# Two-layer trunk with differential attention, gated recurrence, dense and expert feed-forward

A Trainium2 kernel in Tile, and a series of changes to it. Each change is traced through the code, then its result is given.

The kernel streams its weights as [128, 2048] stripes from HBM through a ring of `raw` buffers, and `Weights` splits each stripe into a rounded `hi` on ScalarE and a remainder `lo` on VectorE. For streamed weights, outside the `few` form below, TensorE forms each product from three matmuls of high and low parts, accumulated in PSUM banks drawn from `pa`, `pb` and `pc`. Attention, norm and recurrence steps are queued in `Side` and are traced when `side.tick()`, called between matmuls, or `side.run()` reaches their position. The expert phase gathers the tokens of each expert and branches on the expert's count between a `many` and a `few` form. Tile supplies the semaphores and gives a slot to a new tile only after every accessor of the earlier tile in that slot.

## The inputs

The reference program's inputs, by name, type and shape:

~~~text
x: float32 [1, 256, 1024]
mem: float32 [1, 256, 1024]
a_norm_mix: float32 [1, 1024]
a_w_in: float32 [1, 1024, 2560]
a_lam_q1: float32 [1, 64]
a_lam_k1: float32 [1, 64]
a_lam_q2: float32 [1, 64]
a_lam_k2: float32 [1, 64]
a_subln: float32 [1, 128]
a_mem_norm: float32 [1, 1024]
a_w_mem_kv: float32 [1, 1024, 512]
a_w_out: float32 [1, 1024, 1024]
b_norm_mix: float32 [1, 1024]
b_w_in: float32 [1, 1024, 3328]
b_lb_logits: float32 [1, 768]
b_out_norm: float32 [1, 128]
b_mem_norm: float32 [1, 1024]
b_w_mem_kv: float32 [1, 1024, 512]
b_w_out: float32 [1, 1024, 1024]
dense_norm: float32 [1, 1024]
dense_w_gate_up: float32 [1, 1024, 5632]
dense_w_down: float32 [1, 2816, 1024]
moe_norm: float32 [1, 1024]
moe_router: float32 [1, 1024, 8]
moe_w_gate_up: float32 [1, 8, 1024, 7168]
moe_w_down: float32 [1, 8, 3584, 1024]
final_norm: float32 [1024]
~~~

## The kernel

This version passes the check below. Parts that the changes do not touch are left out, as marked.

~~~python
import math
from contextlib import ExitStack, contextmanager
import numpy as np
import concourse.bass as bass
import concourse.tile as tile
from concourse import mybir
from concourse._compat import with_exitstack
from concourse.engine_type import EngineType
F32 = mybir.dt.float32
F32R = mybir.dt.float32r
I32 = mybir.dt.int32
AF = mybir.ActivationFunctionType
ALU = mybir.AluOpType
AX = mybir.AxisListType
P = 128
D = 1024
S = 256
M = 256
KB = D // P
NH = 6
DW = 768
MH = 4
MD = 64
FFD = 2816
NE = 8
FFE = 3584
NJ = FFE // 512
CAP = 128
HALF = CAP // 2
EPS = 1e-6
LAM0 = 0.8 - 0.6 * float(np.exp(-0.3 * 0))
SLOPES = [float(np.float32(2.0 ** (-8.0 * (i + 1) / NH))) for i in range(NH)]
BIG = 1e32
TINY = 2.0 ** -63
TW = 2048
C_ID, C_UP, C_ONE, C_IOTA, C_END = 0, 128, 256, 384, 512
T_DIST, T_END = 0, 384
R_SUB, R_ON, R_LAM, R_END = 0, 128, 256, 512
G_A, G_AM, G_D, G_B, G_BM, G_MO, G_COLS = range(7)
RAW, RAW2, HL = 4, 5, 3
SB = 3
LINE = 64
NT = 10 + 4 + 4 + 33 + 13 + 4
def _consts():
# ... lines 45 to 58 left out
    for l in range(8):
# ... lines 60 to 69 left out
        if l < 7:
# ... lines 71 to 73 left out
            msk[:, 1, l] = near & (i[:, None] % (2 * b) >= b)
    return c, t, u.reshape(P, 9 * P), msk.reshape(P, 14 * 64)
def _kb(w, c0, n=256):
    return w[:, c0:c0 + n].reshape(KB, P, n).transpose(1, 0, 2)
def _stream(i):
    out = []
    def add(a):
        out.append(np.ascontiguousarray(a).reshape(P, TW))
    aw, bw = i["a_w_in"][0], i["b_w_in"][0]
    kv = [i["a_w_mem_kv"][0], i["b_w_mem_kv"][0]]
    for t in range(3):
        add(_kb(aw, 256 * t))
        add(_kb(aw, 768 + 256 * t))
    add(_kb(aw, 1536))
    add(_kb(aw, 2304))
    for t in range(2):
        add(_kb(kv[0], 256 * t))
    for c0 in (1792, 2048):
        add(_kb(aw, c0))
    for t in range(2):
        add(_kb(kv[1], 256 * t))
    for t in range(4):
        add(_kb(i["a_w_out"][0], 256 * t))
    gu, dn = i["dense_w_gate_up"][0], i["dense_w_down"][0]
    for f in range(FFD // 256):
        add(_kb(gu, 256 * f))
        add(_kb(gu, FFD + 256 * f))
        if f > 0:
            add(dn[256 * (f - 1):256 * f].reshape(2, P, D).transpose(1, 0, 2))
    add(dn[FFD - 256:].reshape(2, P, D).transpose(1, 0, 2))
    for c0 in (768, 1024, 1280, 2304, 2560, 2816, 3072, 0, 256, 512, 1536, 1792, 2048):
        add(_kb(bw, c0))
    for t in range(4):
        add(_kb(i["b_w_out"][0], 256 * t))
    gu, dn = i["moe_w_gate_up"][0], i["moe_w_down"][0]
    units = [(e, j) for e in range(NE) for j in range(NJ)]
    def down(e, j):
        for h in range(2):
            add(dn[e, 512 * j:512 * j + 512, 512 * h:512 * h + 512].reshape(4, P, 512).transpose(1, 0, 2))
    for e, j in units:
        for base in (0, FFE):
            for h in range(2):
                add(gu[e, 512 * h:512 * h + 512, base + 512 * j:base + 512 * j + 512].reshape(4, P, 512).transpose(1, 0, 2))
        down(e, j)
    return np.stack(out)
class Weights:
    def __init__(self, nc, wts, pool, order, queue, side=None):
        self.nc, self.wts, self.order, self.queue, self.side = nc, wts, order, queue, side
        self.pool, self.ring, self.turn = pool, [(pool, "raw", RAW)] * RAW, 0
        self.loads = self.splits = self.used = 0
        self.raw, self.ready, self.late = [], [], []
        self.limit = self.fine = len(order)
    def load(self, parts=1):
        if self.loads >= len(self.order):
            return
        pool, tag, bufs = self.ring[self.turn]
        self.turn = (self.turn + 1) % len(self.ring)
        raw = pool.tile([P, TW], F32, tag=tag, bufs=bufs, name="raw")
        w = TW // parts
        self.raw.append(raw)
        src = self.wts[self.order[self.loads]]
        self.loads += 1
        return [lambda c=c: self.queue.dma_start(raw[:, c:c + w], src[:, c:c + w]) for c in range(0, TW, w)]
    def extend(self, pool, tag, bufs=1, once=False):
        self.ring[self.turn:self.turn] = [(pool, tag, bufs)] * bufs
        at = self.turn
        for _ in range(bufs):
            self.issue()
        if once:
            del self.ring[at]
            self.turn = at % len(self.ring)
    def cut(self, n):
        return 1 if n < self.fine else 2 if n < len(self.order) - 1 else 4
    def issue(self):
        for dma in self.load(self.cut(self.loads)) or ():
            dma()
    def pieces(self, parts):
        while self.loads <= self.splits:
            self.issue()
        raw = self.raw.pop(0)
        hi = self.pool.tile([P, TW], F32R, tag="hi", bufs=HL, name="hi")
        lo = self.pool.tile([P, TW], F32R, tag="lo", bufs=HL, name="lo")
        self.splits += 1
        self.ready.append((hi, lo))
        w = TW // parts
        def first(c):
            self.nc.scalar.activation(hi[:, c:c + w], raw[:, c:c + w], AF.Copy)
        def rest(c):
            self.nc.vector.tensor_tensor(out=lo[:, c:c + w], in0=raw[:, c:c + w], in1=hi[:, c:c + w].bitcast(F32), op=ALU.subtract)
            if c + w == TW:
                self.issue()
        return [(lambda c=c: first(c), lambda c=c: rest(c)) for c in range(0, TW, w)]
    def split(self, parts=1):
        if self.splits >= len(self.order):
            return
        for first, rest in self.pieces(parts):
            first()
            if self.side is not None and parts == 1:
                self.late.append(rest)
                self.side.after(3, self.catch_up)
            else:
                rest()
    def catch_up(self):
        if self.late:
            self.late.pop(0)()
    def next(self, held=0):
        while self.splits < min(self.used - held + HL, self.limit):
            self.split(self.cut(self.splits))
        while len(self.late) >= self.splits - self.used > 0:
            self.catch_up()
        self.used += 1
        return self.ready.pop(0)
class Lined:
    def __init__(self, pool):
        self.pool = pool
    def tile(self, shape, dtype, **kw):
        n = int(np.prod(shape[1:]))
        if -(-n * 4 // 32) * 32 * kw.get("bufs", 1) % LINE == 0:
            return self.pool.tile(shape, dtype, **kw)
        t = self.pool.tile([P, -(-n * 4 // LINE) * LINE // 4], dtype, **kw)[:, :n]
        if len(shape) == 2:
            return t
        names = "abc"[:len(shape) - 1]
        return t.rearrange(f"p ({' '.join(names)}) -> p {' '.join(names)}", **dict(zip(names, shape[1:])))
class Side:
    def __init__(self):
        self.todo, self.n, self.at, self.base = [], 0, 0, 0
    def phase(self):
        self.base = self.at
    def add(self, pos, fn, *args):
        self.after(self.base + pos - self.at, fn, *args)
    def after(self, d, fn, *args):
        self.todo.append((self.at + d, self.n, fn, args))
        self.n += 1
    def tick(self):
        self.at += 1
        self.run(self.at)
    def run(self, upto=1 << 30):
        while self.todo:
            self.todo.sort(key=lambda x: x[:2])
            if self.todo[0][0] > upto:
                return
            _, _, fn, args = self.todo.pop(0)
            fn(*args)
@with_exitstack
def trunk(ctx, tc, xT_in, memT_in, wts, gcols, grows, rows, lbl, router, cst_in, tab_in, u_in, msk_in, out):
    nc = tc.nc
    V, A, T, G = nc.vector, nc.scalar, nc.tensor, nc.gpsimd
    @contextmanager
    def pool(name, side):
        with tc.tile_pool(name=name, bufs=1, side=side, reuse_waits="tile") as p:
            yield Lined(p)
# ... lines 226 to 228 left out
    ps = ctx.enter_context(tc.tile_pool(name="ps", bufs=1, space=bass.MemoryType.PSUM))
    ctx.enter_context(tc.manual_schedule())
    def pa():
        return ps.tile([P, 512], F32, tag="a", bufs=3, name="pa")
    def pb():
        return ps.tile([P, 512], F32, tag="b", bufs=2, name="pb")
    def pc():
        return ps.tile([P, 512], F32, tag="c", bufs=3, name="pc")
    side = Side()
    W = Weights(nc, wts, wp, list(range(NT + NE * NJ * 6)), nc.sync, side)
# ... lines 239 to 245 left out
    W.order[NT:] = moe_order
    def mm3(o, sh, sl, mh, ml, first, last):
        T.matmul(o, lhsT=sh, rhs=mh, start=first, stop=False)
        T.matmul(o, lhsT=sh, rhs=ml, start=False, stop=False)
        T.matmul(o, lhsT=sl, rhs=mh, start=False, stop=last)
    def split(hi, lo, src):
        A.activation(hi, src, AF.Copy)
        V.tensor_tensor(out=lo, in0=src, in1=hi.bitcast(F32), op=ALU.subtract)
    def v2(o):
        return o.rearrange("p (a b) -> p a b", a=2)
    def rstd_of(ss, n, width):
        m = main.tile([P, 4], F32, name="meansq", bufs=4)
        r = main.tile([P, 4], F32, name="rstd", bufs=8)
        V.tensor_scalar(m[:, :width], ss, 1.0 / n, EPS, op0=ALU.mult, op1=ALU.add)
        G.tensor_tensor(out=r[:, :width], in0=m[:, :width], in1=nhalf[:, :width], op=ALU.pow)
        return r
    def scaled_blocks(hi, lo, xT, gi, ks):
        for k in ks:
            gk = gc[:, gi * KB + k:gi * KB + k + 1]
            A.activation(hi[:, k], xT[:, k], AF.Copy, scale=gk)
            V.scalar_tensor_tensor(lo[:, k], xT[:, k], gk, hi[:, k].bitcast(F32), op0=ALU.mult, op1=ALU.subtract)
    class Norm:
        def __init__(self):
            self.sq = {}
        def square(self, xT, ks):
            n = ks[0] // 2
            self.sq[n] = t1.tile([P, 2, S], F32, name="sq", bufs=3)
            A.activation(self.sq[n], xT[:, ks[0]:ks[0] + 2], AF.Square)
        def sum(self, ks):
            n = ks[0] // 2
            if n:
                V.tensor_tensor(out=self.sq[n], in0=self.sq[n], in1=self.sq[n - 1], op=ALU.add)
# ... lines 278 to 283 left out
        def rsqrt(self):
            self.r = rstd_of(self.o[:, 0:2], D, 2)
        def diag(self):
            self.dg = t1.tile([P, 2, P], F32, name="dg")
            for i in range(2):
                V.tensor_scalar(self.dg[:, i], ident, self.r[:, i:i + 1], None, op0=ALU.mult)
        def spread(self):
            o = pc()
            T.matmul(o[:, :S], lhsT=cst[:, C_ONE:C_ONE + P], rhs=self.dg.rearrange("p a b -> p (a b)"), start=True, stop=True)
            self.row = t1.tile([P, S], F32, name="row", bufs=2)
            A.activation(self.row, o[:, :S], AF.Copy)
        def blocks(self, at, xT, ks):
            side.after(at, self.square, xT, ks)
            side.after(at + 2, self.sum, ks)
        def plan(self, at, diag=5, spread=7):
            for d, fn in ((0, self.reduce), (2, self.rsqrt), (diag, self.diag), (spread, self.spread)):
                side.after(at + d, fn)
    def hilo():
        return (main.tile([P, KB, S], F32R, tag="hh", name="hh"), main.tile([P, KB, S], F32R, tag="hl", name="hl"))
    ALLK = tuple(range(KB))
    def group(o, act, w, tok, b, ks, first, last):
        hh, hl = act
        wh, wl = w
        for n, k in enumerate(ks):
            if tok:
                c = slice(b * P, b * P + P)
                mm3(o[:, b], hh[:, k, c], hl[:, k, c], wh[:, k], wl[:, k], first and n == 0, last and n == len(ks) - 1)
            else:
                c = slice(b * P, b * P + P)
                mm3(o[:, b], wh[:, k, c], wl[:, k, c], hh[:, k], hl[:, k], first and n == 0, last and n == len(ks) - 1)
            if n % 2:
                side.tick()
    def taken(held=0):
        return tuple(t.rearrange("p (k n) -> p k n", k=KB) for t in W.next(held))
    def product(act, tok):
        w = taken()
        o = v2(pa())
        for b in range(2):
            group(o, act, w, tok, b, ALLK, True, True)
        return o
    def products_staged(act, tok, stages, n):
        ws = [taken(m) for m in range(n)]
        os = [v2(pa()) for _ in range(n)]
        for m, ks in enumerate(stages):
            for o, w in zip(os, ws):
                for b in range(2):
                    group(o, act, w, tok, b, ks, m == 0 and b == 0, m == len(stages) - 1 and b == 1)
        return os
    def times_row(dst, o, row):
        V.tensor_tensor(out=dst, in0=o, in1=row.unsqueeze(1).to_broadcast([P, 2, S]), op=ALU.mult)
    def times_col(dst, o, r):
        for i in range(2):
            A.activation(dst[:, i], o[:, i], AF.Copy, scale=r[:, i:i + 1])
    def transposed(hi, lo, m, k2):
        o = pc()
        for k in range(2):
# ... lines 340 to 344 left out
    class Softmax:
        def maxima(self, pl, s, srcs, scale):
            self.pl, self.s, self.srcs, self.scale = pl, s, srcs, scale
            self.mx = pl.tile([P, 4], F32, name="mx", bufs=3)
# ... lines 349 to 353 left out
        def exps(self):
            self.r = self.pl.tile([P, 4], F32, name="sm", bufs=4)
# ... lines 356 to 361 left out
        def invert(self):
            V.reciprocal(out=self.r, in_=self.r)
    class MemAttention(Softmax):
        def __init__(self, pl, nb, banks, i, mixed):
            self.pl, self.nb, self.banks, self.i, self.mixed, self.pT, self.om = pl, nb, banks, i, mixed, {}, {}
        def scores(self, qm, km):
# ... lines 368 to 374 left out
        def maximum(self):
            s = self.pl.tile([P, MH, M], F32, tag="s", bufs=self.nb, name="sm_s")
            self.maxima(self.pl, s, [v2(self.o[0]), v2(self.o[1])], MD ** -0.5)
        def turn(self, hh):
# ... lines 379 to 383 left out
            self.pT[hh] = t1.tile([P, 4, P], F32, tag="sq", name="pT", bufs=3)
            A.activation(self.pT[hh].rearrange("p a b -> p (a b)"), pt, AF.Copy)
        def values(self, hh, vm):
            om = pc()
            for h2 in range(2):
                h = h2 * 2 + hh
                for m in range(2):
                    T.matmul(om[:, h2 * MD:(h2 + 1) * MD], lhsT=self.pT[hh][:, h2 * 2 + m], rhs=vm[:, m, h * MD:(h + 1) * MD],
                             start=m == 0, stop=m == 1)
            self.om[hh] = om
# ... lines 394 to 397 left out
        def plan(self, at, qm, km, vm):
            side.add(at, self.scores, qm, km)
            side.add(at + 0, self.maximum)
            side.add(at + 5, self.exps)
            side.add(at + 9, self.invert)
            for hh in range(2):
                side.add(at + 9 + 2 * hh, self.turn, hh)
                side.add(at + 12 + 2 * hh, self.values, hh, vm)
                side.add(at + 13 + 2 * hh, self.scaled, hh)
    ctx.enter_context(pool("edge", "right")).pool.tile([P, 8], F32, name="edge")
# ... lines 408 to 410 left out
    gc = keep.tile([P, G_COLS * KB], F32, name="gc")
    xT = main.tile([P, KB, S], F32, tag="xT", name="xT")
    cst = keep.tile([P, C_END], F32, name="cst")
    rw = t1.tile([P, R_END], F32, name="rw")
    ident = cst[:, C_ID:C_ID + P]
    few = keep.tile([P, 16], F32, name="few")
# ... lines 417 to 420 left out
    memT = keep.tile([P, KB, S], F32, tag="x", name="memT")
    nc.sync.dma_start(gc, gcols)
    with pool("ta", "right") as ta:
        tab = ta.tile([P, T_END], F32, name="tab")
# ... lines 425 to 445 left out
        lg = t1.tile([P, NH], F32, name="lg")
        nc.sync.dma_start(lg, lbl)
        wr = keep.tile([P, KB, NE], F32, name="wr")
        nc.sync.dma_start(wr, router)
        lam = ta.tile([P, 4], F32, name="lam")
        lb = t1.tile([P, 3, NH], F32, name="lb")
        sub = ta.tile([P, P], F32, name="sub")
        qT = ta.tile([P, 6, S], F32, name="qT")
        kT = ta.tile([P, 6, S], F32, name="kT")
        vt = ta.tile([P, 2, DW], F32, name="vt")
        qm = ta.tile([P, 2, S], F32, name="qm")
        mixed = mp.tile([P, 2, D], F32, tag="mixed", name="mixed")
        def scalars():
            ljunk = ta.tile([P, 64], F32, name="ljunk")
# ... lines 460 to 466 left out
        def gained():
            V.tensor_tensor(out=wr, in0=wr, in1=gc[:, G_MO * KB:(G_MO + 1) * KB].unsqueeze(2).to_broadcast([P, KB, NE]), op=ALU.mult)
# ... lines 469 to 475 left out
        class DiffAttention(Softmax):
            def __init__(self, t, i):
                self.t, self.i, self.nk = t, i, P * (i + 1)
# ... lines 479 to 487 left out
            def biased(self):
                t, i, nk = self.t, self.i, self.nk
                tb = tab[:, 0:128] if i == 0 else tab[:, 128:384]
                s = ta.tile([P, 4, S], F32, tag="s", bufs=SB, name="s")[:, :, :nk]
# ... lines 492 to 496 left out
            def combine(self):
                s, r = self.s, self.r
                self.invert()
                rl = ta.tile([P, 4], F32, name="rl", bufs=2)
# ... lines 501 to 505 left out
            def turn(self):
# ... lines 507 to 512 left out
                self.aT = ta.tile([P, 2 * i + 2, P], F32, name=f"aT{i}", bufs=3)
                A.activation(self.aT, pt[:, :2 * nk].rearrange("p (a b) -> p a b", a=2 * i + 2), AF.Copy)
            def values(self):
                t, i = self.t, self.i
                o = pc()
                for h in range(2):
                    c = (2 * t + h) * P
                    for k in range(i + 1):
                        T.matmul(o[:, h * P:(h + 1) * P], lhsT=self.aT[:, h * (i + 1) + k], rhs=vt[:, k, c:c + P],
                                 start=k == 0, stop=k == i)
                self.ov = ta.tile([P, 2 * P], F32, name="ov", bufs=3)
                A.activation(self.ov, o[:, :2 * P], AF.Copy)
                self.ss = ta.tile([P, 2], F32, name="ss2", bufs=3)
                junk = ta.tile([P, P], F32, name="junk")
                for h in range(2):
                    A.activation(junk, self.ov[:, h * P:(h + 1) * P], AF.Square, accum_out=self.ss[:, h:h + 1])
            def rms(self):
                self.r2 = rstd_of(self.ss, P, 2)
# ... lines 531 to 535 left out
            def plan(self, p, v):
                i = self.i
                for pos, fn in ((p, self.scores), (p + 2, self.biased), (p + (5, 7)[i], self.exps),
                                (p + (9, 11)[i], self.combine),
                                (p + (12, 16)[i], self.turn), (v, self.values),
                                (v + 3, self.rms), (v + 6, self.norm)):
                    side.add(pos, fn)
        ma = [None, None]
        kmv = [[kp.tile([P, 2, M], F32, name=f"{c}{n}") for c in ("km", "vm")] for n, kp in ((0, ta), (1, t1))]
        def mem_scaled(n, ks):
            if ma[n] is None:
                ma[n] = ta.tile([P, KB, S], F32R, name="mh"), ta.tile([P, KB, S], F32R, name="ml")
            scaled_blocks(*ma[n], memT, (G_AM, G_BM)[n], ks)
# ... lines 549 to 564 left out
        for n in range(6):
            times_row((qT, kT)[n % 2][:, n // 2 * 2:n // 2 * 2 + 2], os[n] if n < 3 else product(act, False), nx.row)
        def mem_kv(n):
            times_row(kmv[n][0], product(ma[n], False), nm.row)
            times_col(kmv[n][1], product(ma[n], True), nm.r)
        def values(t):
            times_col(vt[:, :, t * 256:(t + 1) * 256], product(act, True), nx.r)
        values(0)
        times_row(qm, product(act, False), nx.row)
        mem_kv(0)
        values(1)
        values(2)
        oact = hilo()
        for k2, p0 in ((0, 97), (1, 102), (3, 107), (2, 109)):
            side.add(p0, transposed, *oact, mixed, k2)
        mem_kv(1)
        side.run()
    with pool("td", "right") as td:
        nd = Norm()
        act = (td.tile([P, KB, S], F32R, name="dh"), td.tile([P, KB, S], F32R, name="dl"))
        def residual(t, o):
            ks = (2 * t, 2 * t + 1)
            V.tensor_tensor(out=xT[:, ks[0]:ks[0] + 2], in0=o, in1=xT[:, ks[0]:ks[0] + 2], op=ALU.add)
            scaled_blocks(*act, xT, G_D, ks)
            if t < 3:
                nd.blocks(1, xT, ks)
            else:
                nd.square(xT, ks)
                nd.sum(ks)
        os = products_staged(oact, False, ((0, 1, 2, 3), (6, 7), (4, 5)), 1)
        for t in range(4):
            residual(t, os[t] if t < 1 else product(oact, False))
        side.phase()
        nd.plan(9, 4, 6)
        def ff(first=False):
            sg = td.tile([P, 2, S], F32, name="sg", bufs=2)
            if first:
                og, ou = products_staged(act, False, ((0, 1, 2, 3, 4, 5), (6, 7)), 2)
                times_row(sg, og, nd.row)
                A.activation(sg, sg, AF.Silu)
            else:
                times_row(sg, product(act, False), nd.row)
                side.after(2, A.activation, sg, sg, AF.Silu)
                ou = product(act, False)
            up = td.tile([P, 2, S], F32, name="up", bufs=2)
            times_row(up, ou, nd.row)
            V.tensor_tensor(out=up, in0=up, in1=sg, op=ALU.mult)
            ah = td.tile([P, 2, S], F32R, name="ah", bufs=2)
            al = td.tile([P, 2, S], F32R, name="al", bufs=2)
            split(ah, al, up)
            return ah, al
        def ff_down(n, a):
            wh, wl = (t.rearrange("p (f n) -> p f n", f=2) for t in W.next())
            last = n == FFD // 256 - 1
            for c in range(KB):
                for f in range(2):
                    mm3(acc[c // 2][:, c % 2 * S:(c % 2 + 1) * S], wh[:, f, c * P:(c + 1) * P], wl[:, f, c * P:(c + 1) * P],
# ... lines 622 to 643 left out
    with pool("th", "left") as th:
        te = t1s.enter_context(pool("te", "right"))
        uc = te.tile([P, 9, P], F32R, name="uc")
        G.dma_start(uc, u_in.rearrange("p (l t) -> p l t", l=9))
        msk = th.tile([P, 2, 7, 64], I32, name="msk")
        nc.gpsimd.dma_start(msk, msk_in.rearrange("p (s l t) -> p s l t", s=2, l=7))
        sig = th.tile([P, NH, S], F32, tag="sg", name="sig")
        kT = th.tile([P, NH, S], F32, name="kT")
        qT = th.tile([P, NH, S], F32, name="qT")
        qm = te.tile([P, 2, S], F32, name="qm")
        fh = te.tile([P, 2, NH, P], F32R, name="fh")
        fl = te.tile([P, 2, NH, P], F32R, name="fl")
        def forget(t, o):
            fz = th.tile([P, 2, S], F32, tag="att", name="fz", bufs=2)
            times_row(fz, o, nb.row)
            sl = slice(2 * t, 2 * t + 2)
            def gates():
                A.activation(sig[:, sl], fz, AF.Sigmoid)
                A.activation(kT[:, sl], fz, AF.Sigmoid, scale=-1.0)
            def keys():
                V.tensor_scalar(sig[:, sl], sig[:, sl], TINY, None, op0=ALU.max)
                for h in (2 * t, 2 * t + 1):
                    V.tensor_scalar(kT[:, h], kT[:, h], lb[:, 2, h:h + 1], None, op0=ALU.mult)
            side.after(2, gates)
            side.after(6, keys)
        def output_gate(t, o):
            for i in range(2):
                A.activation(gs[:, i, 2 * t:2 * t + 2].rearrange("p h t -> p (h t)"), o[:, i], AF.Sigmoid,
                             scale=nb.r[:, i:i + 1])
            def silu():
                for i in range(2):
                    sl = gs[:, i, 2 * t:2 * t + 2].rearrange("p h t -> p (h t)")
                    V.scalar_tensor_tensor(sl, o[:, i], nb.r[:, i:i + 1], sl, op0=ALU.mult, op1=ALU.mult)
                sl = gs[:, :, 2 * t:2 * t + 2].rearrange("p i h t -> p i h t")
                for i in range(2):
                    V.tensor_tensor(out=sl[:, i], in0=sl[:, i],
                                    in1=rw[:, R_ON:R_ON + P].unsqueeze(1).to_broadcast([P, 2, P]), op=ALU.mult)
            side.after(3, silu)
        def logs():
            for h in range(NH):
                A.activation(sig[:, h], sig[:, h], AF.Ln, bias=lb[:, 1, h:h + 1], scale=lb[:, 2, h:h + 1])
        def turn_logs(h2):
            o = pc()
# ... lines 687 to 696 left out
        class Hgrn:
            def __init__(self, g):
                self.g = g
                self.z, self.o = {}, {}
            def decay(self, n):
                if n == 0:
                    self.e = [main.tile([P, 4, 2, 2, P], F32, tag="xT", name="e0")]
                elif n == 4:
                    self.e.append(th.tile([P, 4, 2, 2, P], F32, name="e1"))
# ... lines 706 to 714 left out
            def qk(self):
                return (t[:, 2 * self.g:2 * self.g + 2].rearrange("p h t -> p (h t)") for t in (qT, kT))
            def diagonal(self):
                q2, k2 = self.qk()
                self.at = th.tile([P, 4, P], F32, name="att", bufs=2)
# ... lines 720 to 725 left out
            def decayed(self, l):
                b = 1 << l
                q2, k2 = self.qk()
                zs = th.tile([P, 2, P], F32, name="zs", bufs=2)
                zm = th.tile([P, 2, P], F32, name="zm", bufs=2)
# ... lines 731 to 737 left out
                def part(t, i, half):
                    return t.rearrange("p (h i n two b) -> p h i n two b", h=2, i=2, two=2, b=b)[:, :, i, :, half]
# ... lines 740 to 749 left out
            def merge(self, l):
# ... lines 751 to 757 left out
                else:
                    self.a7 = th.tile([P, 2, P], F32, name="a7")
# ... lines 760 to 766 left out
            def outer(self):
# ... lines 768 to 775 left out
                self.ss = th.tile([P, 4], F32, name="ss4", bufs=2)
# ... lines 777 to 779 left out
            def rms(self):
                self.r = rstd_of(self.ss, P, 4)
# ... lines 782 to 786 left out
            def plan(self, at, step, out_at):
                for n in range(8):
                    side.add(at + n, self.decay, n)
                side.add(at + 5, self.diagonal)
                for l in range(8):
                    p0 = at + 5 + int(step * l)
                    side.add(p0, self.decayed, l)
                    side.add(p0 + 2, self.level, l)
                    side.add(p0 + 3, self.merge, l)
                side.add(out_at - 2, self.flip)
                side.add(out_at, self.outer)
                side.add(out_at + 2, self.rms)
                side.add(out_at + 5, self.norm)
        def prefetch():
            t1s.close()
            W.extend(ctx.enter_context(pool("raw2", "right")), "raw2", RAW2)
# ... lines 803 to 810 left out
        for g, (p0, v0) in enumerate(((63, 93), (75, 98), (88, 109))):
            hg[g].plan(p0, 1.4, v0)
        first, second = products_staged(act, False, ((0, 1, 2, 3), (4, 5), (6, 7)), 2)
        third = product(act, False)
        x = keep.tile([P, 2, D], F32, tag="x", name="x")
        forget(0, first)
        forget(1, second)
        forget(2, third)
        mixed = mp.tile([P, 2, D], F32, tag="mixed", name="mixed")
        gs = th.tile([P, 2, NH, P], F32, name="gs")
        for t in range(3):
            output_gate(t, product(act, True))
        times_row(qm, product(act, False), nb.row)
        for i in range(2):
            MemAttention(te, 1, pa, i, mixed).plan(57 + 16 * i, qm, *kmv[1])
        for t in range(3):
            times_row(qT[:, 2 * t:2 * t + 2], product(act, False), nb.row)
        vt = th.tile([P, 2, DW], F32, tag="sg", name="vt")
        for t in range(3):
            times_col(vt[:, :, t * 256:(t + 1) * 256], product(act, True), nb.r)
        side.run(side.base + 107)
        oact = hilo()
        for k2 in (3, 0, 1):
            transposed(*oact, mixed, k2)
        ws = [taken(n) for n in range(2)]
        os = [v2(pa()) for _ in range(2)]
        for o, w in zip(os, ws):
            for b in range(2):
                group(o, oact, w, True, b, (6, 7, 0, 1, 2, 3), b == 0, False)
        side.run(side.base + 120)
        transposed(*oact, mixed, 2)
    mo = ctx.enter_context(pool("mo", "left"))
    raw3 = ctx.enter_context(pool("raw3", "right"))
    gain = [mo.tile([P, 256], F32, tag=("gx", "gT")[t // 2], bufs=2, name="gain") for t in range(4)]
# ... lines 845 to 848 left out
    xgh = main.tile([P, 2, D], F32R, tag="xT", name="xgh")
    xgl = mo.tile([P, 2, D], F32R, name="xgl")
    bits = mo.tile([P, 16], F32, name="bits")
    ss = bits[:, 0:8].rearrange("p (a b) -> p a b", a=2)
    o_lg = pb()
    low = mo.tile([P, NE, NE], I32, name="low")
# ... lines 855 to 857 left out
    back = mo.tile([P, P], F32, name="back")
    V.memset(back[:, 0:HALF], 0.0)
    V.memset(back[:, HALF:P], -float(HALF))
    fold = mo.tile([P, HALF], F32, name="fold")
    V.tensor_tensor(out=fold, in0=ident[:, 0:HALF], in1=ident[:, HALF:P], op=ALU.add)
    pads = mo.tile([P, 16], F32, name="pads")
    count_by = mo.tile([P, 2, P], F32R, name="count_by")
    A.activation(count_by.rearrange("p a b -> p (a b)"), cst[:, C_UP:C_UP + 2 * P], AF.Copy)
    def route_x(t, o, tb):
        ts_ = slice(tb[0], tb[-1] + 1)
        xs = x[:, ts_, t * 256:(t + 1) * 256]
        V.tensor_tensor(out=xs, in0=o[:, ts_], in1=xs, op=ALU.add)
    def route_turn(t, tb):
# ... lines 871 to 875 left out
        xgT = mo.tile([P, 2, 2, P], F32, tag="alm", name="xgT", bufs=3)
# ... lines 877 to 879 left out
    def route_split(t, tb):
        cs_ = slice(t * 256, (t + 1) * 256)
        ts_ = slice(tb[0], tb[-1] + 1)
        xg = mo.tile([P, 2, 256], F32, tag="ahm", name="xg", bufs=3)
        V.tensor_tensor(out=xg[:, ts_], in0=x[:, ts_, cs_], in1=gain[t].unsqueeze(1).to_broadcast([P, len(tb), 256]), op=ALU.mult)
        split(xgh[:, ts_, cs_], xgl[:, ts_, cs_], xg[:, ts_])
    def warm(n):
        o = pa()
        for _ in range(n):
            T.matmul(o[:, :2 * P], lhsT=count_by[:, 0], rhs=count_by.rearrange("p a b -> p (a b)"), start=True, stop=True)
# ... lines 890 to 895 left out
    def squares(t):
        cs_ = slice(t * 256, (t + 1) * 256)
        junk = mo.tile([P, 512], F32, tag="sgm", name="junk")[:, :256]
# ... lines 899 to 930 left out
    lg = mo.tile([P, 2, NE], F32, name="lgm")
    V.tensor_copy(lg, o_lg[:, :2 * NE].rearrange("p (i e) -> p i e", i=2))
    gt = mo.tile([P, 2, NE, NE], F32, tag="gx", bufs=2, name="gt")
    eq = mo.tile([P, 2, NE, NE], F32, tag="gx", bufs=2, name="eq")
    sel_r = mo.tile([P, 2, NE], F32R, name="sel")
    sel = sel_r.bitcast(F32)
    rank = mo.tile([P, 2, NE], F32, name="rank")
# ... lines 938 to 952 left out
    few_of = mo.tile([P, 2, NE], F32, name="few_of")
    counts = mo.tile([P, 2, NE], I32, name="counts")
    pos = mo.tile([P, 2, NE], F32, name="pos")
    V.tensor_scalar(few_of[:, 0], o[:, 2 * NE:3 * NE], HALF + 0.5, None, op0=ALU.is_lt)
    V.tensor_copy(counts[:, 0], o[:, 2 * NE:3 * NE])
    def slots_of(e):
        slots = mo.tile([P, P], F32, name="slots")
        V.scalar_tensor_tensor(slots, back, few_of[:, 0, e:e + 1], iota, op0=ALU.mult, op1=ALU.add)
        return slots
    slots0 = slots_of(0)
    V.scalar_tensor_tensor(pos, o[:, :2 * NE].rearrange("p (i e) -> p i e", i=2), 1.0, sel, op0=ALU.add, op1=ALU.mult)
    def choose(n, many, few):
        if n is None:
            many()
            return
        with tc.If(n > HALF) as cmp:
            many()
        with cmp.Else():
            few()
    def pad_act():
        A.activation(pads[:, 0:1], one, AF.Copy)
    def pad_dve():
        V.tensor_copy(pads[:, 8:9], one)
    class Gather:
        def __init__(self, e, pos, cr, both=True):
            self.e, self.pos, self.cr, self.both = e, pos, cr, both
            self.n = None
        def onehot(self):
            self.g = mo.tile([P, 2, P], F32R, name="g")
            slots = iota
            if self.both:
                slots = slots_of(self.e) if self.e else slots0
            for i in range(2):
                V.tensor_scalar(self.g[:, i], slots, self.pos[:, i, self.e:self.e + 1], None, op0=ALU.is_equal)
            if self.both:
                self.n = nc.values_load(counts[0:1, 0, self.e:self.e + 1], engines=[EngineType.PE, EngineType.Activation, EngineType.DVE],
                                        min_val=0, max_val=S, skip_runtime_bounds_check_because="a count of the 256 tokens")
            self.x = main.tile([P, 2, KB, P], F32R, tag="hh" if self.e % 2 == 0 else "hl", name="xs")
            self.t = {}
        def rows(self, q):
            o = pc()
            cs_ = slice(256 * q, 256 * q + 256)
            for i in range(2):
                T.matmul(o[:, :256], lhsT=self.g[:, i], rhs=xgh[:, i, cs_], start=i == 0, stop=False)
                T.matmul(o[:, :256], lhsT=self.g[:, i], rhs=xgl[:, i, cs_], start=False, stop=i == 1)
            self.t[q] = mo.tile([P, 256], F32, name="gx", bufs=2)
            A.activation(self.t[q], o[:, :256], AF.Copy)
        def turn(self, q):
            o = pc()
# ... lines 1002 to 1005 left out
            A.activation(hi, o, AF.Copy)
            def rest(dst, c):
                V.tensor_tensor(out=dst[:, :, c], in0=o[:, :, c], in1=hi[:, :, c].bitcast(F32), op=ALU.subtract)
            choose(self.n, lambda: rest(lo, slice(0, P)), lambda: rest(hi, slice(HALF, P)))
# ... lines 1010 to 1014 left out
        def scales(self):
            o = pc()
            for i in range(2):
                T.transpose(out=o[:, i * P:(i + 1) * P], in_=self.g[:, i].bitcast(F32), identity=ident)
            for i in range(2):
                T.matmul(o[:, 2 * P:2 * P + 2], lhsT=self.g[:, i].bitcast(F32), rhs=self.cr[:, i, self.e],
                         start=i == 0, stop=i == 1)
            self.gT = mo.tile([P, 2, P], F32R, name="gT", bufs=2)
            A.activation(self.gT, v2(o[:, :2 * P]), AF.Copy)
            self.cs = mo.tile([P, 2], F32, name="cs", bufs=2)
            A.activation(self.cs, o[:, 2 * P:2 * P + 2], AF.Copy)
    cr = mo.tile([P, 2, NE, 2], F32, name="cr")
    g0 = Gather(0, pos, cr)
    def gather_now(ga):
        ga.onehot()
        for q in range(5):
            ga.step(q)
    g0.onehot()
    V.tensor_copy(few_of[:, 1], o[:, 2 * NE:3 * NE])
    comb = mo.tile([P, 2, NE], F32, name="comb")
# ... lines 1035 to 1055 left out
    for fn, q in ((g0.rows, 0), (g0.rows, 1), (g0.turn, 0), (g0.rows, 2), (g0.turn, 1), (g0.rows, 3), (g0.turn, 2)):
        fn(q)
    def products(n, o, st, w, ks, first, last, lead=None, also=()):
        wh, wl = (t.rearrange("p (k n) -> p k n", k=4) for t in w)
        def many():
            if lead:
                lead[0]()
            for m, k in enumerate(ks):
                T.matmul(o, lhsT=st[0][:, k], rhs=wh[:, k], start=first and m == 0, stop=False)
            for k in ks:
                T.matmul(o, lhsT=st[1][:, k], rhs=wh[:, k], start=False, stop=False)
            for m, k in enumerate(ks):
                T.matmul(o, lhsT=st[0][:, k], rhs=wl[:, k], start=False, stop=last and m == len(ks) - 1)
            for fn, _ in also:
                fn()
        def few():
            if lead:
                lead[1]()
            for m, k in enumerate(ks):
                T.matmul(o, lhsT=st[0][:, k], rhs=wh[:, k], start=first and m == 0, stop=False)
            parts = (slice(0, 512),) if lead else (slice(0, 256), slice(256, 512))
            for k in ks:
                for c in parts:
                    T.matmul(o[:, c], lhsT=st[0][:, k], rhs=wl[:, k, c], start=False, stop=last and k == ks[-1] and c == parts[-1])
            for _, fn in also:
                fn()
        choose(n, many, few)
    ALL4 = (0, 1, 2, 3)
    class Unit:
        def __init__(self, ga, j, y):
            self.ga, self.j, self.y = ga, j, y
        def tile(self, o, h, w, lead=None, also=(), mid=None):
            st = [self.ga.x[:, n, 4 * h:4 * h + 4] for n in range(2)]
            if mid is not None:
                products(self.ga.n, o, st, w, (0, 1), h == 0, False)
                mid()
                products(self.ga.n, o, st, w, (2, 3), False, h == 1, lead, also)
            else:
                products(self.ga.n, o, st, w, ALL4, h == 0, h == 1, lead, also)
# ... lines 1095 to 1101 left out
        def gate(self, h, w, prev, mid=None):
            if h == 0:
                self.og = pa()
                lead = self.follow(prev, 0)
                self.tile(self.og, h, w, lead[0] if lead else None, (), mid)
            else:
                self.tile(self.og, h, w, None, self.follow(prev, 1), mid)
        def up(self, h, w, prev):
            if h == 0:
                self.ou = pa()
                self.sg = mo.tile([P, 512], F32, name="sgm")
                self.sv = mo.tile([P, 512], F32, name="svm")
                self.su = mo.tile([P, 512], F32, name="sum")
            cs, both = self.ga.cs, self.ga.n is not None
            def many():
                if h == 0:
                    A.activation(self.sg, self.og, AF.Silu, scale=cs[:, 1:2])
                else:
                    V.scalar_tensor_tensor(self.su, self.ou, cs[:, 0:1], self.sg, op0=ALU.mult, op1=ALU.mult)
                    if both:
                        pad_act()
            def few():
                if h == 0:
                    A.activation(self.sg, self.og, AF.Copy, scale=cs[:, 1:2])
                else:
                    A.activation(self.sv, self.ou, AF.Copy, scale=cs[:, 0:1])
                    pad_dve()
            self.tile(self.ou, h, w, None, (self.follow(prev, 2) if h == 0 else ()) + ((many, few),))
        def steps(self, step):
            n = 4 * HALF
            if step == 0:
                self.o = pc()
                self.a = mo.tile([P, 4, P], F32R, name="ahm", bufs=3), mo.tile([P, 4, P], F32R, name="alm", bufs=3)
            elif step == 1 and self.ga.n is not None:
                self.act = mo.tile([P, n], F32, name="act")
            hi = self.a[0]
            def many():
                if step == 0:
                    for f in ALL4:
                        T.transpose(out=self.o[:, f * P:(f + 1) * P], in_=self.su[:, f * P:(f + 1) * P], identity=ident)
                elif step == 1:
                    split(*(t.rearrange("p a b -> p (a b)") for t in self.a), self.o)
                elif self.ga.n is not None:
                    pad_act()
                    pad_dve()
            def few():
                if step == 0:
                    for m, src in enumerate((self.sg, self.sv)):
                        for f in ALL4:
                            T.matmul(self.o[:, m * n + f * HALF:m * n + (f + 1) * HALF], lhsT=src[:, f * P:(f + 1) * P], rhs=fold,
                                     start=True, stop=True)
                elif step == 1:
                    A.activation(self.act, self.o[:, :n], AF.Silu)
                    V.tensor_tensor(out=self.act, in0=self.o[:, n:2 * n], in1=self.act, op=ALU.mult)
                else:
                    act = self.act.rearrange("p (f n) -> p f n", f=4)
                    A.activation(hi[:, :, 0:HALF], act, AF.Copy)
                    V.tensor_tensor(out=hi[:, :, HALF:P], in0=act, in1=hi[:, :, 0:HALF].bitcast(F32), op=ALU.subtract)
# ... lines 1160 to 1177 left out
    class Scatter:
        def __init__(self, ga, y):
            self.ga, self.y, self.s = ga, y, {}
        def split(self, c):
            self.s[c] = mo.tile([P, 512], F32R, tag="ahm", bufs=3, name="yh"), mo.tile([P, 512], F32R, tag="alm", bufs=3, name="yl")
            split(*self.s[c], self.y[c])
        def add(self, c, i):
            yh, yl = self.s[c]
            o = pc()
            T.matmul(o, lhsT=self.ga.gT[:, i], rhs=yh, start=True, stop=False)
            T.matmul(o, lhsT=self.ga.gT[:, i], rhs=yl, start=False, stop=True)
            sl = x[:, i, c * 512:(c + 1) * 512]
            V.tensor_tensor(out=sl, in0=o, in1=sl, op=ALU.add)
        def split_halves(self):
            for n in (2, 3):
                self.s[n] = tuple(mo.tile([P, 512], F32R, tag=t, bufs=3, name="y2")[:, :256] for t in ("ahm", "alm"))
# ... lines 1194 to 1206 left out
    ssf = mo.tile([P, 2, 3], F32, name="ssf")
    def squares_of(c, w, n):
        for i in range(2):
            if n + i < 3:
                junk = mo.tile([P, 512], F32, tag="sgm", name="junk")[:, :w]
                A.activation(junk, x[:, i, c:c + w], AF.Square, accum_out=ssf[:, i, n:n + 1])
            else:
                junk = mo.tile([P, 256], F32, tag="gx", name="junk", bufs=2)
# ... lines 1215 to 1274 left out
        def half():
            for i in range(2):
                scat.add(0, i)
# ... lines 1278 to 1283 left out
    W.side = None
    W.fine = len(W.order) - 8
    def start():
        g0.turn(3)
        g0.scales()
        W.catch_up()
        A.activation(pads[:, 1:2], one, AF.Silu)
    experts(W, pos, cr, g0, start)
    grow = mp.tile([P, TW], F32, tag="mixed", name="grow")[:, :D]
    nc.sync.dma_start(grow, bass.AP(tensor=grows.tensor, offset=grows.offset + D, ap=[[0, P], [1, D]]))
    def finish(queue):
        res = wp.tile([P, TW], F32, tag="raw", bufs=RAW, name="res").rearrange("p (i n) -> p i n", i=2)
        s2 = bits[:, 8:10]
        V.tensor_reduce(out=s2, in_=ssf, axis=AX.X, op=ALU.add)
        r = rstd_of(s2, D, 2)
        halves = [slice(c, c + 512) for c in (0, 512)]
        for cs_ in halves:
            V.tensor_tensor(out=res[:, 1, cs_], in0=x[:, 1, cs_], in1=grow[:, cs_], op=ALU.mult)
        for cs_ in halves:
# ... lines 1303 to 1315 left out
def kernel(**inputs):
# ... lines 1317 to 1336 left out
    args = [nc.dram_tensor(k, v.shape, mybir.dt.from_np(v.dtype), kind="ExternalInput").ap() for k, v in arrays.items()]
    out = nc.dram_tensor("out_0", (S, D), F32, kind="ExternalOutput").ap()
# ... lines 1339 to 1343 left out
~~~

## The check

Each version is built for the chip and then run in the instruction-level simulator with its race detector on. The run must end, and the outputs must be finite and agree with the reference within bounds. A version can fail by a data race (a PSUM bank conflict among them), a semaphore race, a deadlock, NaN or inf, wrong values, a read of memory that it has not written, or a refusal by the build. The simulator fills memory that was never written with NaN and refuses most reads of bytes that still belong to an earlier tile. Tile gives a tile its slot at its first write; tiles of one tag take their slots in the order in which the code first writes them, while other ready work may be reordered; a deadlock over slots is found when the kernel is built.

## Change 1, to the kernel above

~~~diff
--- before.py
+++ after.py
@@ -123,6 +123,7 @@
         self.loads = self.splits = self.used = 0
         self.raw, self.ready, self.late = [], [], []
         self.limit = self.fine = len(order)
+        self.refills, self.whole = 0, None
     def load(self, parts=1):
         if self.loads >= len(self.order):
             return
@@ -147,6 +148,9 @@
     def issue(self):
         for dma in self.load(self.cut(self.loads)) or ():
             dma()
+    def refill(self):
+        self.refills += 1
+        self.issue()
     def pieces(self, parts):
         while self.loads <= self.splits:
             self.issue()
@@ -160,11 +164,13 @@
             self.nc.scalar.activation(hi[:, c:c + w], raw[:, c:c + w], AF.Copy)
         def rest(c):
             self.nc.vector.tensor_tensor(out=lo[:, c:c + w], in0=raw[:, c:c + w], in1=hi[:, c:c + w].bitcast(F32), op=ALU.subtract)
-            if c + w == TW:
-                self.issue()
+            if c + w == TW and self.whole is None:
+                self.refill()
         return [(lambda c=c: first(c), lambda c=c: rest(c)) for c in range(0, TW, w)]
     def split(self, parts=1):
         if self.splits >= len(self.order):
+            return
+        if self.whole is not None and parts == 1 and self.whole(self.order[self.splits], self.split_most):
             return
         for first, rest in self.pieces(parts):
             first()
@@ -173,10 +179,21 @@
                 self.side.after(3, self.catch_up)
             else:
                 rest()
+    def split_most(self, choose):
+        raw = self.raw[0]
+        self.pieces(1)
+        hi, lo = self.ready.pop()
+        self.ready.append((hi, lo, raw))
+        def parts(c):
+            self.nc.scalar.activation(hi[:, :c], raw[:, :c], AF.Copy)
+            self.nc.vector.tensor_tensor(out=lo[:, :c], in0=raw[:, :c], in1=hi[:, :c].bitcast(F32), op=ALU.subtract)
+        choose(lambda: parts(TW), lambda: parts(TW - 512))
     def catch_up(self):
         if self.late:
             self.late.pop(0)()
     def next(self, held=0):
+        while self.whole is not None and self.refills < self.used:
+            self.refill()
         while self.splits < min(self.used - held + HL, self.limit):
             self.split(self.cut(self.splits))
         while len(self.late) >= self.splits - self.used > 0:
@@ -581,7 +598,8 @@
         side.run()
     with pool("td", "right") as td:
         nd = Norm()
-        act = (td.tile([P, KB, S], F32R, name="dh"), td.tile([P, KB, S], F32R, name="dl"))
+        dhl = td.tile([P, KB, 2, S], F32R, name="dhl")
+        act = dhl[:, :, 0], dhl[:, :, 1]
         def residual(t, o):
             ks = (2 * t, 2 * t + 1)
             V.tensor_tensor(out=xT[:, ks[0]:ks[0] + 2], in0=o, in1=xT[:, ks[0]:ks[0] + 2], op=ALU.add)
@@ -973,6 +991,7 @@
         A.activation(pads[:, 0:1], one, AF.Copy)
     def pad_dve():
         V.tensor_copy(pads[:, 8:9], one)
+    count_of = {}
     class Gather:
         def __init__(self, e, pos, cr, both=True):
             self.e, self.pos, self.cr, self.both = e, pos, cr, both
@@ -987,6 +1006,7 @@
             if self.both:
                 self.n = nc.values_load(counts[0:1, 0, self.e:self.e + 1], engines=[EngineType.PE, EngineType.Activation, EngineType.DVE],
                                         min_val=0, max_val=S, skip_runtime_bounds_check_because="a count of the 256 tokens")
+                count_of[self.e] = self.n
             self.x = main.tile([P, 2, KB, P], F32R, tag="hh" if self.e % 2 == 0 else "hl", name="xs")
             self.t = {}
         def rows(self, q):
@@ -1056,7 +1076,8 @@
     for fn, q in ((g0.rows, 0), (g0.rows, 1), (g0.turn, 0), (g0.rows, 2), (g0.turn, 1), (g0.rows, 3), (g0.turn, 2)):
         fn(q)
     def products(n, o, st, w, ks, first, last, lead=None, also=()):
-        wh, wl = (t.rearrange("p (k n) -> p k n", k=4) for t in w)
+        wh, wl, *raw = (t.rearrange("p (k n) -> p k n", k=4) for t in w)
+        assert not raw or ks == ALL4 and lead is None
         def many():
             if lead:
                 lead[0]()
@@ -1071,12 +1092,17 @@
         def few():
             if lead:
                 lead[1]()
-            for m, k in enumerate(ks):
-                T.matmul(o, lhsT=st[0][:, k], rhs=wh[:, k], start=first and m == 0, stop=False)
-            parts = (slice(0, 512),) if lead else (slice(0, 256), slice(256, 512))
-            for k in ks:
+            halves = slice(0, 256), slice(256, 512)
+            parts = (slice(0, 512),) if lead else halves
+            if raw:
+                T.matmul(o, lhsT=st[0][:, 3].bitcast(F32), rhs=raw[0][:, 3], start=first, stop=False)
+            split = ks[:3] if raw else ks
+            for m, k in enumerate(split):
+                for c in halves if raw and m else (slice(0, 512),):
+                    T.matmul(o[:, c], lhsT=st[0][:, k], rhs=wh[:, k, c], start=first and m == 0 and not raw, stop=False)
+            for k in split:
                 for c in parts:
-                    T.matmul(o[:, c], lhsT=st[0][:, k], rhs=wl[:, k, c], start=False, stop=last and k == ks[-1] and c == parts[-1])
+                    T.matmul(o[:, c], lhsT=st[0][:, k], rhs=wl[:, k, c], start=False, stop=last and k == split[-1] and c == parts[-1])
             for _, fn in also:
                 fn()
         choose(n, many, few)
@@ -1288,6 +1314,13 @@
         g0.scales()
         W.catch_up()
         A.activation(pads[:, 1:2], one, AF.Silu)
+    def whole(t, split):
+        n = count_of[(t - NT) // (6 * NJ)]
+        if (t - NT) % 6 not in (1, 4) or n is None:
+            return False
+        split(lambda many, few: choose(n, many, few))
+        return True
+    W.whole = whole
     experts(W, pos, cr, g0, start)
     grow = mp.tile([P, TW], F32, tag="mixed", name="grow")[:, :D]
     nc.sync.dma_start(grow, bass.AP(tensor=grows.tensor, offset=grows.offset + D, ap=[[0, P], [1, D]]))
~~~

The change makes some expert weight splits branch on the expert's token count, leaving the last 512 columns unsplit for few tokens and feeding them to the matmul from `raw`, moves refills into `next`, and joins the dense activations in `dhl`. Two things are to be checked: whether each `raw` buffer is refilled only after its last reader, and whether `few` reads only the columns of `hi` and `lo` that `split_most` wrote.

Once `W.whole` is set, `rest` loads nothing and `next` refills under `self.refills < self.used`. Entered with `used` equal to u, it makes refills only up to u, and stripes 0 to u-1 have already been handed out by `self.ready.pop(0)`, `raw` included. Each refill is a new `pool.tile`, so Tile holds its DMA until every accessor of the slot's earlier tile, `few`'s matmul on `raw[0][:, 3]` among them, is done. That matmul needs only stripes loaded earlier, so no circle forms. Splits lead use by `HL` = 3, while `RAW` and `RAW2` give 9 slots.

`split_most` writes 2048 columns under `many` and `TW - 512` = 1536 under `few`. With `k=4` a block is 512 columns, so the short form fills blocks 0, 1 and 2. In `products`, `few` takes block 3 from `raw` and loops `hi` and `lo` over `ks[:3]`; the assertion fixes `ks == ALL4`. Each expert owns 6 * 7 = 42 stripes, so `count_of` gives the split the same `self.n` as the expert's products. Both branches therefore agree.

Verdict: it passes the check.

Result: the version passed the check.

## Change 2, on top of change 1

~~~diff
--- before.py
+++ after.py
@@ -79,6 +79,9 @@
     out = []
     def add(a):
         out.append(np.ascontiguousarray(a).reshape(P, TW))
+    def pair(w, c0):
+        for h in range(2):
+            add(w[512 * h:512 * h + 512, c0:c0 + 512].reshape(4, P, 512).transpose(1, 0, 2))
     aw, bw = i["a_w_in"][0], i["b_w_in"][0]
     kv = [i["a_w_mem_kv"][0], i["b_w_mem_kv"][0]]
     for t in range(3):
@@ -101,8 +104,13 @@
         if f > 0:
             add(dn[256 * (f - 1):256 * f].reshape(2, P, D).transpose(1, 0, 2))
     add(dn[FFD - 256:].reshape(2, P, D).transpose(1, 0, 2))
-    for c0 in (768, 1024, 1280, 2304, 2560, 2816, 3072, 0, 256, 512, 1536, 1792, 2048):
+    for c0 in (768, 1024, 1280):
         add(_kb(bw, c0))
+    pair(bw, 2304)
+    for c0 in (2816, 3072, 0, 256, 512):
+        add(_kb(bw, c0))
+    pair(bw, 1536)
+    add(_kb(bw, 2048))
     for t in range(4):
         add(_kb(i["b_w_out"][0], 256 * t))
     gu, dn = i["moe_w_gate_up"][0], i["moe_w_down"][0]
@@ -338,6 +346,17 @@
         for b in range(2):
             group(o, act, w, tok, b, ALLK, True, True)
         return o
+    def product_pair(act):
+        os = [pa(), pa()]
+        hh, hl = act
+        for h in range(2):
+            wh, wl = (t.rearrange("p (k n) -> p k n", k=4) for t in W.next())
+            for i in range(2):
+                c = slice(i * P, i * P + P)
+                for k in range(4):
+                    mm3(os[i], hh[:, 4 * h + k, c], hl[:, 4 * h + k, c], wh[:, k], wl[:, k], h == 0 and k == 0, h == 1 and k == 3)
+                    side.tick()
+        return os
     def products_staged(act, tok, stages, n):
         ws = [taken(m) for m in range(n)]
         os = [v2(pa()) for _ in range(n)]
@@ -614,18 +633,32 @@
             residual(t, os[t] if t < 1 else product(oact, False))
         side.phase()
         nd.plan(9, 4, 6)
+        def wide(dst):
+            wh, wl = taken()
+            for b in range(2):
+                o = pa()
+                c = slice(b * P, b * P + P)
+                for k in ALLK:
+                    T.matmul(o, lhsT=wh[:, k, c], rhs=dhl[:, k].rearrange("p n s -> p (n s)"), start=k == 0, stop=False)
+                    T.matmul(o[:, :S], lhsT=wl[:, k, c], rhs=dhl[:, k, 0], start=False, stop=k == KB - 1)
+                    if k % 2:
+                        side.tick()
+                A.activation(dst[:, b], o[:, S:], AF.Copy)
+                V.tensor_tensor(out=dst[:, b], in0=o[:, :S], in1=dst[:, b], op=ALU.add)
         def ff(first=False):
             sg = td.tile([P, 2, S], F32, name="sg", bufs=2)
+            up = td.tile([P, 2, S], F32, name="up", bufs=2)
             if first:
                 og, ou = products_staged(act, False, ((0, 1, 2, 3, 4, 5), (6, 7)), 2)
                 times_row(sg, og, nd.row)
                 A.activation(sg, sg, AF.Silu)
+                times_row(up, ou, nd.row)
             else:
-                times_row(sg, product(act, False), nd.row)
+                wide(sg)
+                times_row(sg, sg, nd.row)
                 side.after(2, A.activation, sg, sg, AF.Silu)
-                ou = product(act, False)
-            up = td.tile([P, 2, S], F32, name="up", bufs=2)
-            times_row(up, ou, nd.row)
+                wide(up)
+                times_row(up, up, nd.row)
             V.tensor_tensor(out=up, in0=up, in1=sg, op=ALU.mult)
             ah = td.tile([P, 2, S], F32R, name="ah", bufs=2)
             al = td.tile([P, 2, S], F32R, name="al", bufs=2)
@@ -686,12 +719,12 @@
             side.after(6, keys)
         def output_gate(t, o):
             for i in range(2):
-                A.activation(gs[:, i, 2 * t:2 * t + 2].rearrange("p h t -> p (h t)"), o[:, i], AF.Sigmoid,
+                A.activation(gs[:, i, 2 * t:2 * t + 2].rearrange("p h t -> p (h t)"), o[i], AF.Sigmoid,
                              scale=nb.r[:, i:i + 1])
             def silu():
                 for i in range(2):
                     sl = gs[:, i, 2 * t:2 * t + 2].rearrange("p h t -> p (h t)")
-                    V.scalar_tensor_tensor(sl, o[:, i], nb.r[:, i:i + 1], sl, op0=ALU.mult, op1=ALU.mult)
+                    V.scalar_tensor_tensor(sl, o[i], nb.r[:, i:i + 1], sl, op0=ALU.mult, op1=ALU.mult)
                 sl = gs[:, :, 2 * t:2 * t + 2].rearrange("p i h t -> p i h t")
                 for i in range(2):
                     V.tensor_tensor(out=sl[:, i], in0=sl[:, i],
@@ -836,16 +869,20 @@
         forget(2, third)
         mixed = mp.tile([P, 2, D], F32, tag="mixed", name="mixed")
         gs = th.tile([P, 2, NH, P], F32, name="gs")
-        for t in range(3):
-            output_gate(t, product(act, True))
+        os = product_pair(act)
+        for t in range(2):
+            output_gate(t, [o[:, t * 256:(t + 1) * 256] for o in os])
+        o = product(act, True)
+        output_gate(2, [o[:, 0], o[:, 1]])
         times_row(qm, product(act, False), nb.row)
         for i in range(2):
             MemAttention(te, 1, pa, i, mixed).plan(57 + 16 * i, qm, *kmv[1])
         for t in range(3):
             times_row(qT[:, 2 * t:2 * t + 2], product(act, False), nb.row)
         vt = th.tile([P, 2, DW], F32, tag="sg", name="vt")
-        for t in range(3):
-            times_col(vt[:, :, t * 256:(t + 1) * 256], product(act, True), nb.r)
+        for i, o in enumerate(product_pair(act)):
+            A.activation(vt[:, i, 0:512], o, AF.Copy, scale=nb.r[:, i:i + 1])
+        times_col(vt[:, :, 512:], product(act, True), nb.r)
         side.run(side.base + 107)
         oact = hilo()
         for k2 in (3, 0, 1):
~~~

The change computes two output-gate tiles and two value tiles of the second mixer through `product_pair`, and has `wide` multiply the high weights by both halves of `dhl` in one matmul. Two things are to be checked: whether both halves of `o` in `wide` hold complete sums when `dst` is formed, and whether the columns of `vt` that `Hgrn.outer` reads are written before its planned positions.

In `wide`, the first matmul of each `k` writes all 512 columns of `o`: `wh` times the high half of `dhl` in `o[:, :S]`, and times the low half in `o[:, S:]`. The second adds `wl` times the high half to `o[:, :S]`. Only `k == 0` starts the group, and both reads of `o` follow the eighth `k`, so both halves are complete.

`hg[g].plan` runs before `products_staged`, and `base` never exceeds `at`, so `outer` of group 0, planned at 93, is due within 93 ticks of that call. The ticks are 16 staged, 8 for `third`, 16 + 8 for the gates, 8 for `qm` and 24 for `qT`: 80. The value `product_pair` then ticks on every `k`, 2 * 2 * 4 = 16 times, reaching 96 before it returns. Both copies into `vt[:, i, 0:512]` stand after that return.

`outer` is therefore traced no later than tick 93, when `vt` has had no first write. `vt` shares tag `"sg"` with `sig`, so the bytes read still belong to `sig`.

Verdict: it reads memory that it has not written, or goes out of bounds.

Result: the version read memory that it had not written, or went out of bounds.

~~~text
RuntimeError: Attempt to read data for sbuf tensor vt_4342 (id: 424) accessed memory that's potentially conflicting with
  - sig_3479 (line 217, id: 341)
~~~

## Change 3, on top of change 1

~~~diff
--- before.py
+++ after.py
@@ -614,18 +614,32 @@
             residual(t, os[t] if t < 1 else product(oact, False))
         side.phase()
         nd.plan(9, 4, 6)
+        def wide(dst):
+            wh, wl = taken()
+            for b in range(2):
+                o = pa()
+                c = slice(b * P, b * P + P)
+                for k in ALLK:
+                    T.matmul(o, lhsT=wh[:, k, c], rhs=dhl[:, k].rearrange("p n s -> p (n s)"), start=k == 0, stop=False)
+                    T.matmul(o[:, :S], lhsT=wl[:, k, c], rhs=dhl[:, k, 0], start=False, stop=k == KB - 1)
+                    if k % 2:
+                        side.tick()
+                A.activation(dst[:, b], o[:, S:], AF.Copy)
+                V.tensor_tensor(out=dst[:, b], in0=o[:, :S], in1=dst[:, b], op=ALU.add)
         def ff(first=False):
             sg = td.tile([P, 2, S], F32, name="sg", bufs=2)
+            up = td.tile([P, 2, S], F32, name="up", bufs=2)
             if first:
                 og, ou = products_staged(act, False, ((0, 1, 2, 3, 4, 5), (6, 7)), 2)
                 times_row(sg, og, nd.row)
                 A.activation(sg, sg, AF.Silu)
+                times_row(up, ou, nd.row)
             else:
-                times_row(sg, product(act, False), nd.row)
+                wide(sg)
+                times_row(sg, sg, nd.row)
                 side.after(2, A.activation, sg, sg, AF.Silu)
-                ou = product(act, False)
-            up = td.tile([P, 2, S], F32, name="up", bufs=2)
-            times_row(up, ou, nd.row)
+                wide(up)
+                times_row(up, up, nd.row)
             V.tensor_tensor(out=up, in0=up, in1=sg, op=ALU.mult)
             ah = td.tile([P, 2, S], F32R, name="ah", bufs=2)
             al = td.tile([P, 2, S], F32R, name="al", bufs=2)
~~~

The change computes the dense gate and up products after the first with `wide`, which multiplies the high weights by both halves of `dhl` in one matmul and adds the two halves of the result into `dst`. Two things are to be checked: whether both halves of `o` hold complete sums when `dst` is formed, and whether the deferred `AF.Silu` on `sg` falls between its `times_row` and its multiplication into `up`.

For each `b`, `wide` takes one bank. The matmul with `rhs=dhl[:, k].rearrange("p n s -> p (n s)")` covers 512 columns, high half then low half; the matmul with `wl` covers `o[:, :S]`. `start` is set only at `k == 0` on the full-width matmul, so nothing later clears the bank. After eight `k`, `o[:, :S]` holds `wh` and `wl` times high, and `o[:, S:]` holds `wh` times low, the three terms of `mm3`. The last write to `o[:, S:]` has `stop=False`, but the `wl` matmul at `k == KB - 1`, in the same bank, ends the group with `stop=True`; on hardware, the Trainium skill's PSUM page says, the last flag has no observable effect. Both reads are traced after the loop, and Tile orders them behind the matmuls. `dst[:, b]` is complete.

`times_row(sg, sg, nd.row)` is traced before `side.after(2, A.activation, sg, sg, AF.Silu)`. `wide(up)` ticks at every odd `k`, 4 times per `b` and 8 in all, so its second tick traces the `AF.Silu`. The multiplication by `sg` follows `times_row(up, up, nd.row)`, after all 8 ticks. Tile orders these accesses of `sg` as traced, so the multiplication reads the activated gate.

Verdict: it passes the check.

Result: the version passed the check.

## Change 4, on top of change 3

~~~diff
--- before.py
+++ after.py
@@ -79,6 +79,9 @@
     out = []
     def add(a):
         out.append(np.ascontiguousarray(a).reshape(P, TW))
+    def pair(w, c0):
+        for h in range(2):
+            add(w[512 * h:512 * h + 512, c0:c0 + 512].reshape(4, P, 512).transpose(1, 0, 2))
     aw, bw = i["a_w_in"][0], i["b_w_in"][0]
     kv = [i["a_w_mem_kv"][0], i["b_w_mem_kv"][0]]
     for t in range(3):
@@ -88,8 +91,7 @@
     add(_kb(aw, 2304))
     for t in range(2):
         add(_kb(kv[0], 256 * t))
-    for c0 in (1792, 2048):
-        add(_kb(aw, c0))
+    pair(aw, 1792)
     for t in range(2):
         add(_kb(kv[1], 256 * t))
     for t in range(4):
@@ -101,7 +103,12 @@
         if f > 0:
             add(dn[256 * (f - 1):256 * f].reshape(2, P, D).transpose(1, 0, 2))
     add(dn[FFD - 256:].reshape(2, P, D).transpose(1, 0, 2))
-    for c0 in (768, 1024, 1280, 2304, 2560, 2816, 3072, 0, 256, 512, 1536, 1792, 2048):
+    for c0 in (768, 1024, 1280):
+        add(_kb(bw, c0))
+    pair(bw, 2304)
+    for c0 in (2816, 3072, 0, 256, 512):
+        add(_kb(bw, c0))
+    for c0 in (1536, 1792, 2048):
         add(_kb(bw, c0))
     for t in range(4):
         add(_kb(i["b_w_out"][0], 256 * t))
@@ -338,6 +345,17 @@
         for b in range(2):
             group(o, act, w, tok, b, ALLK, True, True)
         return o
+    def product_pair(act):
+        os = [pa(), pa()]
+        hh, hl = act
+        for h in range(2):
+            wh, wl = (t.rearrange("p (k n) -> p k n", k=4) for t in W.next())
+            for i in range(2):
+                c = slice(i * P, i * P + P)
+                for k in range(4):
+                    mm3(os[i], hh[:, 4 * h + k, c], hl[:, 4 * h + k, c], wh[:, k], wl[:, k], h == 0 and k == 0, h == 1 and k == 3)
+                    side.tick()
+        return os
     def products_staged(act, tok, stages, n):
         ws = [taken(m) for m in range(n)]
         os = [v2(pa()) for _ in range(n)]
@@ -700,12 +718,12 @@
             side.after(6, keys)
         def output_gate(t, o):
             for i in range(2):
-                A.activation(gs[:, i, 2 * t:2 * t + 2].rearrange("p h t -> p (h t)"), o[:, i], AF.Sigmoid,
+                A.activation(gs[:, i, 2 * t:2 * t + 2].rearrange("p h t -> p (h t)"), o[i], AF.Sigmoid,
                              scale=nb.r[:, i:i + 1])
             def silu():
                 for i in range(2):
                     sl = gs[:, i, 2 * t:2 * t + 2].rearrange("p h t -> p (h t)")
-                    V.scalar_tensor_tensor(sl, o[:, i], nb.r[:, i:i + 1], sl, op0=ALU.mult, op1=ALU.mult)
+                    V.scalar_tensor_tensor(sl, o[i], nb.r[:, i:i + 1], sl, op0=ALU.mult, op1=ALU.mult)
                 sl = gs[:, :, 2 * t:2 * t + 2].rearrange("p i h t -> p i h t")
                 for i in range(2):
                     V.tensor_tensor(out=sl[:, i], in0=sl[:, i],
@@ -850,8 +868,11 @@
         forget(2, third)
         mixed = mp.tile([P, 2, D], F32, tag="mixed", name="mixed")
         gs = th.tile([P, 2, NH, P], F32, name="gs")
-        for t in range(3):
-            output_gate(t, product(act, True))
+        os = product_pair(act)
+        for t in range(2):
+            output_gate(t, [o[:, t * 256:(t + 1) * 256] for o in os])
+        o = product(act, True)
+        output_gate(2, [o[:, 0], o[:, 1]])
         times_row(qm, product(act, False), nb.row)
         for i in range(2):
             MemAttention(te, 1, pa, i, mixed).plan(57 + 16 * i, qm, *kmv[1])
~~~

The change computes the first two output-gate tiles of the second mixer through `product_pair`, and uses `pair` to lay out their weights and those of the last two value tiles of the first mixer. Two things are to be checked: whether the columns of `vt` that `DiffAttention.values` reads are written before its planned positions, and whether each bank from `pa` keeps its products until the deferred `silu` of `output_gate` has read them.

`product_pair` has one call, `os = product_pair(act)`, for the gates. `values(1)` and `values(2)` in the first mixer still call `product(act, True)`, 8 ticks each, so `vt` is written at the ticks of the version it starts from, and the timing holds. `pa` has 3 banks: the pair takes two and the next `product` the third. That product's third tick traces both deferred `silu` reads, before `qm` asks for a fourth bank, so the banks hold too.

The stream, however, now has `pair(aw, 1792)` in stripes 10 and 11, after 6 + 1 + 1 + 2 others; these are the stripes `values(1)` and `values(2)` take. `pair` lays out 4 row blocks of 512 columns, while `taken` views each stripe as `k=KB`, 8 blocks of 256.

In stripe 10, block `k` thus holds weight rows of block `k // 2` and columns from 1792 + 256 * (`k` % 2). Activation block 1 meets weight rows 0 to 127 from column 2048. In stripe 11, activation block 0 meets rows from 512. `vt[:, :, 256:768]` is wrong, and `DiffAttention.values` multiplies by it, so the output is wrong.

Verdict: it gives wrong values.

Result: the version gave wrong values.

~~~text
output 0 (1, 256, 1024): relative error 1.389e+00 (under 2e-2 is asked for); farthest at (0, 17, 646): 36.3680534362793 for -14.64729118347168
~~~
